# A change to a kernel

A Trainium2 kernel in raw Bass. Each change is traced through the code before it is run; then its result is given, and at the end why.

## The inputs

From the reference program:

~~~python
D_MODEL = 2048
BATCH = 1
SEQ = 256
DEPTH = 2
N_META = 16
N_A = DEPTH // 2
N_B = DEPTH - N_A
HG_KDIM = 128
HG_HEADS = D_MODEL // HG_KDIM
HG_FDIM = HG_HEADS * HG_KDIM
HG_VDIM = D_MODEL // HG_HEADS
CHUNK = 64
FOX_HEADS = 16
FOX_HDIM = D_MODEL // FOX_HEADS
Q_BLOCK = 128
EPS = 1e-6
MASK_VALUE = -1e30
DEPTH_2 = 1
HYENA_WIDTH = 1024
HYENA_ORDER = 2
HYENA_EMB = 33
HYENA_FILTER_HIDDEN = 64
HYENA_FAST_DECAY = 0.3
HYENA_SLOW_DECAY = 1.5
HYENA_TARGET = 1e-2
MLSTM_WIDTH = 1024
MLSTM_HEADS = 4
MLSTM_HEAD_DIM = MLSTM_WIDTH // MLSTM_HEADS
MLSTM_CHUNK = 128
N_MLSTM_GATES = 4 * MLSTM_HEADS
SHORT_CONV = 3
SHORT_CONV_CH = 3 * HYENA_WIDTH + 2 * MLSTM_WIDTH
IN_COLS = SHORT_CONV_CH + 2 * MLSTM_WIDTH + N_MLSTM_GATES + 2 * D_MODEL
FFN_HIDDEN = -(-8 * D_MODEL // (3 * 256)) * 256
RMS_EPS = 1e-6
_drawn_inputs = setup_inputs
def setup_inputs(seed=0):
    out = dict(first_inputs(seed))
    for name, value in second_inputs(seed + 1).items():
        if name != "x":
            out[name + "_2"] = value
    return out
def setup_inputs(seed=0):
    import zlib
    import numpy as np
    out = dict(_drawn_inputs(seed))
    spreads = {}
    factors = {'gamma_lb': 6.844,
     'a_norm': 3.129,
     'a_out_norm': 4.174,
     'kv_norm': 8.0,
     'fox_b_f': 4.451,
     'fox_k_norm': 8.0,
     'b_norm': 8.0,
     'b_q_norm': 8.0,
     'filt_freq1_2': 30.072,
     'filt_freq2_2': 30.968,
     'norm1_w_2': 8.0,
     'w_in_2': 3.483,
     'conv_w_2': 3.466,
     'conv_b_2': 64.0,
     'filt_w1_2': 3.624,
     'filt_b1_2': 4.386,
     'filt_w2_2': 3.616,
     'filt_b2_2': 8.0,
     'filt_w3_2': 3.584,
     'hyena_bias_2': 5.976,
     'mlstm_gate_bias_2': 64.0,
     'w_branch_a_2': 3.52,
     'w_branch_b_2': 64.0,
     'w_out_2': 3.473,
     'norm2_w_2': 64.0,
     'w_gate_up_2': 33.992,
     'w_down_2': 34.008}
    for name, (base, spread) in spreads.items():
        noise = np.random.default_rng([zlib.crc32(name.encode()), seed]).standard_normal(out[name].shape)
        drawn = base * np.exp(spread * noise) if base else spread * noise
        out[name] = jnp.asarray(drawn.astype(out[name].dtype))
    for name, factor in factors.items():
        out[name] = (out[name] * factor).astype(out[name].dtype)
    return out
~~~

## The kernel

This version passes the check below. Parts that the changes do not touch are left out, as marked.

~~~python
from contextlib import ExitStack
import numpy as np
import concourse.bass as bass
from concourse import mybir
F32 = mybir.dt.float32
F32R = mybir.dt.float32r
U32 = mybir.dt.uint32
ALU = mybir.AluOpType
ACT = mybir.ActivationFunctionType
X = mybir.AxisListType.X
P = 128
D = 2048
NT = D // P
META, SEQ = 16, 256
T = META + SEQ
HEADS = 16
# ... lines 17 to 30 left out
COLS = {}
# ... lines 32 to 36 left out
    COLS[_name] = _n
    _n += _w
NPARAM = _n
# ... lines 40 to 44 left out
class Product:
    chunks = 0
# ... lines 47 to 102 left out
        before = self.prologue + sum(a + b for a, b in self.fills[:i])
# ... lines 104 to 111 left out
    Product.chunks, Product.uses = 0, [0, 0]
# ... lines 113 to 129 left out
def program(nc, stream, h_in, params, consts, masks_a, mask_fox, mask_ml, dft, windows, z_pos, w1, w2, w3, gain_f, f_rows, out):
# ... lines 131 to 140 left out
    with ExitStack() as ctx:
        sems = {}
        def S(name):
            if name not in sems:
                sems[name] = ctx.enter_context(nc.semaphore(name))
            return sems[name]
        def sb(stack, name, shape, dt=F32):
            return stack.enter_context(nc.sbuf_tensor(name, shape, dt))
# ... lines 149 to 152 left out
        par = sb(ctx, "par", [P, NPARAM])
# ... lines 154 to 159 left out
        ident = cst[:, 0:128]
        ones = cst[:, 143:144]
        all_ones = ones.to_broadcast([P, P])
        PS = ctx.enter_context(nc.psum_tensor("PS", [P, 8, 512], F32))
# ... lines 164 to 193 left out
        with ExitStack() as ph:
            f_y = sb(ph, "f_y", [P, 2, D])
            f_gain = sb(ph, "f_gain", [P, D])
# ... lines 197 to 199 left out
        x_hi_flat = sb(ctx, "XH", [P, NT * T + 4 * STEP], F32R)
        x_lo_flat = sb(ctx, "XL", [P, NT * T + 4 * STEP], F32R)
        with ExitStack() as ph:
            AQ = sb(ph, "AQ", [P, NT, T])
# ... lines 204 to 216 stand in the diff
            BK = sb(ph, "BK", [P, NT, T])
            BV = sb(ph, "BV", [P, NT, T])
            BQ = sb(ph, "BQ", [P, NT, SEQ])
            BZ = sb(ph, "BZ", [P, NT, SEQ])
# ... lines 221 to 224 left out
            b_gq = sb(ph, "b_gq", [P, NT])
# ... lines 226 to 239 left out
        with ExitStack() as ph:
# ... lines 241 to 243 left out
            with ExitStack() as sub:
                MV = sb(sub, "MV", [P, HT, SEQ])
                QK = sb(sub, "QK", [P, 2 * HT, SEQ])
                ml_m = sb(sub, "ml_m", [P, 2, 2, SEQ])
                dftm = sb(sub, "dftm", [P, 4, 2, P])
# ... lines 249 to 283 left out
        def x_piece(flat, q, n):
            if n == T:
                return flat[:, WIDE + 4 * q * T:WIDE + 4 * (q + 1) * T].rearrange("p (k t) -> p k t", t=T)
            return flat[:, bass.ds(q * (4 * SEQ) + (KICK + STEP), 4 * SEQ)].rearrange("p (k t) -> p k t", t=SEQ)
        def x_parts(flat, q, n):
            whole = x_piece(flat, q, n)
# ... lines 290 to 295 stand in the diff
            return AZ[:, :, :] if g == 0 else AV[:, 4 * g - 4:4 * g, :]
        block = ctx.enter_context(nc.Block())
# ... lines 298 to 318 left out
        def follow(eng, q, chunk, before, parts, mid=lambda: None, at=2, early={}, late={}, ready=0, nth=2):
# ... lines 320 to 344 left out
        def _(sp):
# ... lines 346 to 350 left out
            sp.dma_start(par[:, 0:NT], params[:, 0:NT]).then_inc(S("params_landed"), 16)
# ... lines 352 to 362 left out
            sp.dma_start(par[:, NT:NPARAM], params[:, NT:NPARAM]).then_inc(S("params_landed"), 16)
# ... lines 364 to 369 left out
            for n, (tb, part) in enumerate(((0, 0), (0, 1), (1, 0), (1, 1))):
# ... lines 371 to 374 left out
                cols = slice(1024 * part, 1024 * part + 1024)
                sp.dma_start(out[tb, :, cols], f_y[:, tb, cols]).then_inc(S("stored"), 16)
            sp.wait_ge(S("stored"), 64)
# ... lines 378 to 389 stand in the diff
            gp.dma_start(f_w[:, 1, :], w2).then_inc(S("mlp_landed"), 16)
            gp.wait_ge(S("f_sum"), 2)
            for a, b in ((0, 144), (144, 416)):
                gp.dma_start(f_rows[:, a:b], F_row[:, 1, 0:b - a]).then_inc(S("f_stored"), 16)
            gp.wait_ge(S("f_stored"), 32)
            for h in range(HEADS):
                if h >= 2:
                    gp.wait_ge(S("b_logit"), 2 * (h - 1))
                gp.dma_start(b_G[h % 2][:, :], mask_fox).then_inc(S(f"b_bias{h % 2}"), 16)
                gp.wait_ge(S(f"b_bias{h % 2}"), 32 * (h // 2) + 16)
# ... lines 400 to 411 stand in the diff
                for part in range(2):
                    gp.wait_ge(S("y_k"), 2 * u + part + 1)
                    even, odd = y_EO[:, part, 0, :], y_EO[:, part, 1, :]
                    gp.tensor_tensor(y_K[:, part, 0, :], even, odd, ALU.add).then_inc(S("y_bins"), 1)
                    gp.tensor_tensor(y_K[:, part, 1, :], even, odd, ALU.subtract).then_inc(S("y_bins"), 1)
            filter_bins(0)
            gp.wait_ge(S("y_filt"), 4 * 2)
            gp.dma_start(w3_t[:, :, :], w3[1]).then_inc(S("w3_landed"), 16)
            gp.wait_ge(S("y_windowed"), 2 * 2)
            gp.dma_start(y_win[:, :, :], windows[:, :, 512:1024]).then_inc(S("window_landed"), 16)
# ... lines 422 to 428 stand in the diff
            def hi_part(flat, q, n, src):
                for dst, tiles in x_parts(flat, q, n):
                    ins = act.activation(dst, src[:, tiles, :], ACT.Copy)
                return ins
            def own(ins, name=None, count=None):
                if name is None:
                    n_self[0] += 1
                name, count = name or "act_own", count or n_self[0]
                ins.then_inc(S(name), 1)
                act.wait_ge(S(name), count)
            def chunk(q, p, gg, c):
# ... lines 440 to 442 left out
                act.activation(halves(hi, s, q.tokens, q.shift), raw_halves(s), ACT.Copy).then_inc(hi_ready, 1)
            def prep(k):
                act.wait_ge(landed[k % RING], 16 * (k // RING + 1))
                act.wait_ge(chunk_used, k + 1)
                act.activation(halves(hi, k % RING, tokens_of(k)), raw_halves(k % RING), ACT.Copy).then_inc(hi_ready, 1)
# ... lines 448 to 458 left out
            def squares(q, scratch, tok0, n):
                act.activation(scratch[:, 4 * q:4 * q + 4, 0:n], H[:, 4 * q:4 * q + 4, tok0:tok0 + n],
                               ACT.Square).then_inc(S("squares"), 1)
# ... lines 462 to 482 left out
            def filter_sine(layer):
                act.wait_ge(S("f_arg"), layer + 1)
                own(act.activation(h2_sum[0:FILT, :] if layer else f_t[:, 1, :], f_t[:, 0, :], ACT.Sin), "f_sin", layer + 1)
                if layer:
                    back = slice(FILT, 2 * FILT)
                    act.activation(h2_dif[0:FILT, :], h2_sum[0:FILT, :], ACT.Copy).then_inc(S("h2_ready"), 1)
                    act.activation(h2_sum[back, 1:SEQ], h2_sum[0:FILT, 1:SEQ], ACT.Copy).then_inc(S("h2_ready"), 1)
                    act.activation(h2_dif[back, 1:SEQ], h2_sum[0:FILT, 1:SEQ], ACT.Copy, scale=-1.0).then_inc(S("h2_ready"), 1)
            def a_piece(k):
                def do():
                    act.wait_ge(S("xg_ready"), 4 * k + 4)
                    act.activation(x_piece(x_hi_flat, k, T), AB[:, 4 * k:4 * k + 4, :], ACT.Copy).then_inc(S("xh_ready"), 1)
# ... lines 495 to 497 left out
            def a_opening():
                act.wait_ge(S("w_first"), 16)
                act.wait_ge(chunk_used, 1)
                act.activation(halves(hi, 0, T)[:, 0, :], raw_halves(0)[:, 0, :], ACT.Copy).then_inc(S("first_act"), 1)
                act.wait_ge(S("xg_ready"), 2)
                act.activation(x_piece(x_hi_flat, 0, T)[:, 0:2, :], AB[:, 0:2, :], ACT.Copy).then_inc(S("first_act"), 1)
                act.wait_ge(landed[0], 16)
                act.activation(halves(hi, 0, T)[:, 1, :], raw_halves(0)[:, 1, :], ACT.Copy).then_inc(hi_ready, 1)
                act.wait_ge(S("xg_ready"), 4)
                act.activation(x_piece(x_hi_flat, 0, T)[:, 2:4, :], AB[:, 2:4, :], ACT.Copy).then_inc(S("xh_ready"), 1)
# ... lines 508 to 511 left out
            def a_first_sums():
# ... lines 513 to 515 left out
                act.activation(gam[:, 3:5, :], gam[:, 1:3, :], ACT.Exp).then_inc(S("gam_exp"), 1)
# ... lines 517 to 523 left out
            def with_log(p, gg):
                quarter = 2 * (p - 4) + gg
                act.wait_ge(S("a_forget"), 4 * quarter + 4)
                act.activation(AB[:, 4 * quarter:4 * quarter + 4, :], AF[:, 4 * quarter:4 * quarter + 4, :],
                               ACT.Ln).then_inc(S("a_log"), 1)
            tail = follow(act, q, chunk, lambda: None,
# ... lines 530 to 545 stand in the diff
            def a_silu(g):
                act.wait_ge(S("a_zout"), 4 * g + 4)
                act.activation(a_gates(g), a_gates(g), ACT.Silu).then_inc(S("a_gate"), 1)
            def a_inverse(g):
# ... lines 550 to 552 left out
                act.activation(v, v, ACT.Exp, scale=-0.5).then_inc(S("a_inv"), 1)
# ... lines 554 to 562 left out
            act.wait_ge(S("a_summed"), HEADS)
            own(act.activation(dec[:, :, :], AB[:, :, 15::64], ACT.Exp), "a_decay", 1)
            act.wait_ge(S("a_cleared"), 1)
# ... lines 566 to 571 stand in the diff
            for i in range(HEADS):
                s = i % 2
                if 0 < i < HEADS - 1:
                    a_exps(i + 1)
# ... lines 576 to 585 stand in the diff
                if i >= 2:
                    a_out_copy(i - 2)
# ... lines 588 to 629 left out
            def b_log(n):
# ... lines 631 to 636 left out
                act.activation(b_roots(n // 8, w)[:, n % 8, :], PS[:, b_bank[n], 0:w], ACT.Ln, bias=eps_t[:, :],
                               scale=1.0 / P).then_inc(S("b_log"), 1)
# ... lines 639 to 876 left out
        def _(dve):
            n_self = [0]
            def own(ins, name=None, count=None):
                if name is None:
                    n_self[0] += 1
                name, count = name or "dve_own", count or n_self[0]
                ins.then_inc(S(name), 1)
                dve.wait_ge(S(name), count)
            def own_last(ins):
                n_self[0] += 1
                ins.then_inc(S("dve_own"), 1)
# ... lines 888 to 929 left out
            def input_pieces(name, i, gain, scratch, tok0, n, tail):
                pieces = [input_piece(name, scratch, n, k) for k in range(4)]
                def last():
# ... lines 933 to 1019 left out
            def a_first_sums():
# ... lines 1021 to 1023 left out
                dve.tensor_tensor(gam[:, 1, :], g0, gam[:, 0, :], ALU.subtract).then_inc(S("gam_diff"), 1)
                dve.tensor_tensor(gam[:, 2, :], g1, gam[:, 0, :], ALU.subtract).then_inc(S("gam_diff"), 1)
                dve.wait_ge(S("gam_exp"), 1)
                own(dve.tensor_tensor(gam[:, 0, :], gam[:, 3, :], gam[:, 4, :], ALU.add))
                own(dve.reciprocal(gam[:, 0, :], gam[:, 0, :]))
# ... lines 1029 to 1038 stand in the diff
                if (p, gg) == (0, 0):
                    a_first_sums()
                    a_clear()
                scaled(q, AQ, 0)(p, gg)
            def forget(p, gg):
                quarter = 2 * (p - 4) + gg
# ... lines 1045 to 1117 stand in the diff
                    .then_inc(S("a_zout"), 1)
            def a_finish(g):
# ... lines 1120 to 1130 left out
            for k in range(RING):
                if k == RING - 1:
# ... lines 1133 to 1144 stand in the diff
                if 0 < i < HEADS - 1:
                    a_diffs(i + 1)
                if i:
# ... lines 1148 to 1158 stand in the diff
                if i >= 1:
                    a_states(i - 1)
# ... lines 1161 to 1184 left out
            def b_input():
# ... lines 1186 to 1193 left out
                own(dve.tensor_tensor(F_row[:, 0, :], PS[0:HEADS, 0, 0:T], small[0:HEADS, 1, :], ALU.mult))
                dve.sem_inc(bank_free[0], 1)
# ... lines 1196 to 1203 stand in the diff
                own(dve.scalar_tensor_tensor(out=F_row[:, 4, :], in0=F_row[:, 0, :], scalar=0.0, in1=F_row[:, 3, :],
                                             op0=ALU.min, op1=ALU.subtract))
                own(dve.tensor_tensor_scan(F_row[:, 5, :], ones[0:HEADS, 0:1].to_broadcast([HEADS, T]), F_row[:, 4, :], 0.0,
# ... lines 1207 to 1228 left out
            def b_logits(h):
# ... lines 1230 to 1234 left out
                for i, (a, b) in enumerate(((0, 144), (144, 416))):
                    dve.scalar_tensor_tensor(out=b_L[s][:, a:b], in0=PS[:, 4, a:b],
                                             scalar=b_FQ[:, HEADS * i + h:HEADS * i + h + 1],
                                             in1=b_G[s][:, a:b], op0=ALU.add, op1=ALU.add).then_inc(S("b_logit"), 1)
# ... lines 1239 to 1321 left out
            def conv(dst_tiles, tile0):
                rest = MG[:, 2 * NT - GROUP:2 * NT, :]
                def after(p, gg):
# ... lines 1325 to 1333 left out
                    def col(name, j, k=0):
# ... lines 1335 to 1381 left out
            def mlstm(fill):
                def arguments(n):
# ... lines 1384 to 1387 left out
                    dve.tensor_tensor(m_NM[s][:, :, :], PS[:, 2, 0:SEQ].unsqueeze(1).to_broadcast([P, 2, SEQ]),
                                      ml_m[:, d, :, :], ALU.add).then_inc(S("m_arg"), 1)
# ... lines 1390 to 1409 left out
                def both_ways(h):
                    dve.wait_ge(S("m_fw"), 2 * h + 2)
                    if h:
                        dve.wait_ge(S("m_yt"), h)
                    for tb in range(2):
# ... lines 1415 to 1421 stand in the diff
                    if n == 0:
                        dve.memset(m_VT[:, :, :, 2 * P:2 * P + 1], 1.0).then_inc(S("m_ones"), 1)
# ... lines 1424 to 1439 left out
            def hyena():
                def windowed(u):
                    if u % 2 == 0:
                        dve.wait_ge(S("window_landed"), 16 * (u // 2 + 1))
                    for way, t in enumerate((y_SUM[:, :, :], y_FB[:, 0, :, :])):
# ... lines 1445 to 1447 left out
                        bank = filter_bank[u][way]
                        dve.tensor_tensor(t, PS[:, bank:bank + 2, :], y_win[:, :, :], ALU.mult).then_inc(S("y_windowed"), 1)
# ... lines 1450 to 1461 left out
                def spectra_product(u, part, between=lambda: None):
                    dve.wait_ge(S("y_bins"), 4 * u + 4)
                    cols = slice(SEQ * part, SEQ * part + SEQ)
# ... lines 1465 to 1479 left out
                def gated(u, part):
                    half, o = u // 2, u % 2
# ... lines 1482 to 1589 left out
            def final_last(tb):
                return dve.scalar_tensor_tensor(out=f_y[:, tb, 1536:D], in0=PS[:, 6 + tb, :], scalar=f_rs[:, 2, tb:tb + 1],
                                                in1=f_gain[:, 1536:D], op0=ALU.mult, op1=ALU.mult)
            def final_gain(p, gg):
                g = 2 * p + gg
# ... lines 1595 to 1601 stand in the diff
                    return
                dve.wait_ge(S("f_gained"), 3)
# ... lines 1604 to 1612 left out
        def _(pe):
# ... lines 1614 to 1617 left out
            def product(q, xh=x_hi_flat, xl=x_lo_flat, between={}, pieces=None, opening=False):
                def pair(p, first):
                    for gg in range(2):
                        pe.wait_ge(bank_free[gg], p + (q.use0[gg] + 1))
                        for c in range(q.k_chunks):
# ... lines 1623 to 1628 left out
                            for kk in range(2):
# ... lines 1630 to 1638 left out
                                for j in range(GROUP):
                                    col = slice(128 * j, 128 * j + 128)
# ... lines 1641 to 1652 left out
            def mini(m):
                pe.wait_ge(bank_free[0], m.use0[0] + 1)
                for c in range(2):
                    s = (m.c0 + c) % RING
                    pe.wait_ge(lo_ready, m.c0 + c + RING + 1)
                    for kk in range(8):
                        k = 8 * c + kk
                        col = slice(128 * kk, 128 * kk + 128)
# ... lines 1661 to 1663 left out
            def columns(q, chunk, bank, col0, kks=range(8), pieces=None):
# ... lines 1665 to 1669 left out
                for kk in kks:
# ... lines 1671 to 1673 left out
                    col = slice(128 * kk, 128 * kk + 128)
# ... lines 1675 to 1730 left out
            pe.wait_ge(S("eps_set"), 1)
            for _ in range(7):
# ... lines 1733 to 1783 stand in the diff
                if h >= 1:
                    pe.wait_ge(S("a_var"), h)
                pe.matmul(PS[:, 5, 0:T], all_ones, AF[:, h, :], start=True, stop=True).then_inc(S("a_osum"), 1)
            def a_gate_units(first, n):
                for u in range(first, first + n):
# ... lines 1789 to 1797 left out
            for i in range(HEADS):
                if i >= 2:
# ... lines 1800 to 1805 stand in the diff
                    a_norms(i - 2)
# ... lines 1807 to 1814 left out
            product(prod["kv"], between={6: lambda: squares_sum(1, AB, T), 7: lambda: pe.wait_ge(S("rms_ready"), 2)})
# ... lines 1816 to 1857 left out
            def b_outputs(h):
                vt, pt = b_VT[h % 2], b_PT[h % 2]
# ... lines 1860 to 1990 left out
            def y_spectrum(bank, m, src, bias=()):
                for k in range(2):
                    flat = bias if k == 0 else ()
# ... lines 1994 to 2037 left out
            def branch_column(f):
# ... lines 2039 to 2043 left out
                for k in range(HT):
                    if f == 0 and k % 4 == 0:
                        pe.wait_ge(S("xl_ready"), q.x_ready + k // 4 + 1)
                    col = slice(128 * k, 128 * k + 128)
# ... lines 2048 to 2050 left out
            def y_back(u, part):
# ... lines 2052 to 2054 left out
                for j in (2 * part, 2 * part + 1):
                    for a in range(2):
                        col = SEQ * (j % 2) + 128 * a
                        for i, m in enumerate((sin_i, cos_i)):
                            w = (y_T[:, i, 0, :] if a else y_FB[:, 1, i, :])[:, 128 * j:128 * j + 128]
                            ins = pe.matmul(PS[:, y_back_bank[u] + part, col:col + 128], w,
                                            dftm[:, m, a, :], start=i == 0, stop=i == 1)
# ... lines 2062 to 2068 stand in the diff
            y_filter_sines(0)
            branch_column(0)
# ... lines 2071 to 2087 left out
            pe.wait_ge(S("branch_b"), NT)
# ... lines 2089 to 2102 left out
def constants():
    f = np.float32
# ... lines 2105 to 2115 stand in the diff
    qi = np.arange(P)[:, None]
    fox[:, 0:144] = np.where(np.arange(144)[None] <= META + qi, 0, MASKED)
    fox[:, 144:416] = np.where(np.arange(272)[None] <= META + 128 + qi, 0, MASKED)
# ... lines 2119 to 2128 left out
    dft = np.stack([np.cos(ang), np.sin(ang) * turned, np.cos(ang).T / SEQ, (np.sin(ang) * turned).T / SEQ])
    dft = dft.reshape(4, 2, P, 2, P)
    dft = np.concatenate([dft[:2, :, :, 0], dft[2:, 0].transpose(0, 2, 1, 3)]).transpose(2, 0, 1, 3).astype(f)
# ... lines 2132 to 2140 left out
def lay_out(v):
# ... lines 2142 to 2153 left out
    par = np.zeros((P, NPARAM), np.float32)
# ... lines 2155 to 2157 left out
    for name, key in (("a_norm", "a_norm"), ("a_out_norm", "a_out_norm"), ("kv_norm", "kv_norm"), ("k_norm", "fox_k_norm"),
                      ("b_norm", "b_norm"), ("q_norm", "b_q_norm"), ("norm1", "norm1_w_2"), ("norm2", "norm2_w_2"),
                      ("norm_f", "norm_f_w_2"), ("hyena_bias", "hyena_bias_2"), ("conv_b", "conv_b_2"),
                      ("conv_w", "conv_w_2")):
# ... lines 2162 to 2184 left out
~~~

## The check

Each version is built for the chip and then run in the instruction-level simulator with its race detector on. The run must end, and the outputs must be finite and agree with the reference within bounds. A version can fail by a data race, a semaphore race, a deadlock, NaN or inf, wrong values, a read of memory that it has not written, or a refusal by the build. The simulator fills memory that was never written with NaN and refuses most reads of bytes that still belong to an earlier tile. The race detector takes semaphore waits and drains, with what follows from them, as order. Queue order serves between TensorE's matmuls and transposes, except in the row-tile case below; on another engine it does not order a compute instruction's write after an earlier compute instruction's read, whatever the distance. It also counts as data races, when nothing orders them, two engines on one PSUM bank and 32-partition quadrant, reads included; two matmuls from different row tiles of one tiling mode into one bank and quadrant; and two Pool instructions in which different Q7 cores both read or both write the same 16 partitions, the cores being counted from each operand's start partition. A wait on an engine's compute instruction covers its earlier compute instructions. Most reads of SBUF or PSUM bytes last written under another tensor's name are refused, padding included.

## Change 1, to the kernel above

~~~diff
--- before.py
+++ after.py
@@ -204,13 +204,17 @@
             AF = sb(ph, "AF", [P, NT, T])
             AV = sb(ph, "AV", [P, NT, T])
             AZ = sb(ph, "AZ", [P, 4, T])
-            a_W = [sb(ph, f"a_W{s}", [P, 3, T]) for s in range(2)]
-            a_VT = [sb(ph, f"a_VT{s}", [P, 384]) for s in range(2)]
-            a_KT = [sb(ph, f"a_KT{s}", [P, 512]) for s in range(2)]
-            a_AM = [sb(ph, f"a_AM{s}", [P, T]) for s in range(2)]
-            a_SS = [sb(ph, f"a_SS{s}", [P, 4, 128]) for s in range(2)]
+            a_W = [sb(ph, f"a_W{s}", [P, 960]) for s in range(2)]
+            a_VT = [sb(ph, f"a_VT{s}", [P, SEQ]) for s in range(2)]
+            a_KT = [sb(ph, f"a_KT{s}", [P, 2, 128]) for s in range(2)]
+            a_AM = [sb(ph, f"a_AM{s}", [P, SEQ]) for s in range(2)]
+            a_SS = [sb(ph, f"a_SS{s}", [P, 2, 128]) for s in range(2)]
+            a_MW = sb(ph, "a_MW", [P, 4, HEADS * META])
+            a_MV = sb(ph, "a_MV", [P, HEADS * META])
+            a_MK = sb(ph, "a_MK", [P, 2, 128])
+            a_MA = sb(ph, "a_MA", [P, HEADS * META])
             AB = sb(ph, "AB", [P, NT, T])
-            a_m = sb(ph, "a_m", [P, 2, T])
+            a_m = sb(ph, "a_m", [P, 3, T])
             gam = sb(ph, "gam", [P, 7, NT])
             dec = sb(ph, "dec", [P, HEADS, 5])
         with ExitStack() as ph:
@@ -290,6 +294,16 @@
             if n == T or not isinstance(q, int) or q > 0:
                 return [(whole, slice(0, 4))]
             return [(x_tile(flat, 0, n).unsqueeze(1), slice(0, 1)), (whole[:, 1:4, :], slice(1, 4))]
+        def a_intra_part(h, i):
+            return a_W[h % 2][:, SEQ * i:SEQ * i + SEQ]
+        def a_chunk_keys(h):
+            return a_W[h % 2][:, 512:896].rearrange("p (c t) -> p c t", t=128)[:, :, 0:64]
+        def a_cross_queries(h):
+            return a_W[h % 2][:, 832:960].rearrange("p (c t) -> p c t", c=2)
+        def of_chunks(t, h):
+            return t[:, h, META:].rearrange("p (c t) -> p c t", c=4)
+        def per_head(flat):
+            return flat.rearrange("p (h t) -> p h t", h=HEADS)
         def a_gate(tile):
             return AZ[:, tile, :] if tile < 4 else AV[:, tile - 4, :]
         def a_gates(g):
@@ -378,12 +392,18 @@
         @block.gpsimd
         def _(gp):
             gp.wait_ge(S("h_landed3"), 16)
-            gp.dma_start(a_m[:, :, :], masks_a).then_inc(S("masks_a_landed"), 16)
+            gp.dma_start(a_m[:, :, :], masks_a).then_inc(S("tables_landed"), 16)
+            gp.wait_ge(S("a_decay"), 1)
             for h in range(HEADS):
                 gp.wait_ge(S("a_exp"), 4 * (h + 1))
-                w = a_W[h % 2]
-                gp.tensor_tensor(w[:, 2, :], AF[:, h, :], w[:, 2, :], ALU.mult).then_inc(S("a_state_in"), 1)
-                gp.tensor_tensor(AB[:, h, :], AQ[:, h, :], AB[:, h, :], ALU.mult).then_inc(S("a_state_in"), 1)
+                if h >= 2:
+                    gp.wait_ge(S("a_att"), h - 1)
+                x, queries, exps = a_cross_queries(h), of_chunks(AQ, h), of_chunks(AB, h)
+                gp.tensor_tensor(x, queries[:, 1::2, :], exps[:, 1::2, :], ALU.mult).then_inc(S("a_state_in"), 1)
+                gp.tensor_tensor(exps[:, 0::2, :], queries[:, 0::2, :], exps[:, 0::2, :], ALU.mult).then_inc(S("a_state_in"), 1)
+                gp.wait_ge(S("a_state_in"), 3 * h + 1)
+                gp.tensor_tensor(exps[:, 1::2, :], x, dec[:, h, 1:4:2].unsqueeze(2).to_broadcast([P, 2, 64]), ALU.mult)\
+                    .then_inc(S("a_state_in"), 1)
             gp.wait_ge(S("xl_ready"), x_split["b_in"])
             gp.dma_start(zp[:, :], z_pos).then_inc(S("mlp_landed"), 16)
             gp.dma_start(f_w[0:EMB, 0, :], w1).then_inc(S("mlp_landed"), 16)
@@ -400,12 +420,12 @@
                 gp.dma_start(b_G[h % 2][:, :], f_rows[h:h + 1, :].to_broadcast([P, 416]), accum_op=ALU.add)\
                     .then_inc(S(f"b_bias{h % 2}"), 16)
             gp.wait_ge(S("xl_ready"), x_split["w2"])
-            gp.dma_start(ml_m[:, :, :, :], mask_ml).then_inc(S("mask_ml_landed"), 16)
+            gp.dma_start(ml_m[:, :, :, :], mask_ml).then_inc(S("tables_landed"), 16)
             gp.wait_ge(S("m_vt"), 4)
             gp.dma_start(w3_t[:, :, :], w3[0]).then_inc(S("w3_landed"), 16)
             gp.dma_start(y_win[:, :, :], windows[:, :, 0:512]).then_inc(S("window_landed"), 16)
             gp.wait_ge(S("m_spread"), 2 * MH)
-            gp.dma_start(dftm[:, :, :, :], dft).then_inc(S("dft_landed"), 16)
+            gp.dma_start(dftm[:, :, :, :], dft).then_inc(S("tables_landed"), 16)
             def filter_bins(u):
                 if u:
                     gp.wait_ge(S("y_prod"), u)
@@ -422,7 +442,7 @@
             for u in range(1, 4):
                 filter_bins(u)
             gp.wait_ge(chunk_used, prod["down"].c0 + RING)
-            gp.dma_start(f_gain[:, :], gain_f).then_inc(S("gain_f_landed"), 16)
+            gp.dma_start(f_gain[:, :], gain_f).then_inc(S("tables_landed"), 16)
         @block.scalar
         def _(act):
             n_self = [0]
@@ -530,16 +550,31 @@
                           [(2, first(a_first_sums, through(q, AQ, 0, ACT.Silu, "a_act"))),
                            (2, through(q, AF, 2, ACT.Sigmoid, "a_act")), (2, with_log)], early=a_early, ready=1)
             def a_exps(h):
-                w = a_W[h % 2]
-                act.wait_ge(S("a_diff"), 4 * (h + 1))
-                own(act.activation(w[:, 1, :], w[:, 0, :], ACT.Exp, scale=-1.0), "a_exp", 4 * h + 1)
-                act.activation(w[:, 0, :], w[:, 0, :], ACT.Exp).then_inc(S("a_exp"), 1)
-                act.activation(w[:, 2, :], w[:, 2, :], ACT.Exp).then_inc(S("a_exp"), 1)
-                act.activation(AB[:, h, :], AB[:, h, :], ACT.Exp).then_inc(S("a_exp"), 1)
+                act.wait_ge(S("a_diff"), 2 * (h + 1))
+                w0, keys = a_intra_part(h, 0), a_chunk_keys(h)
+                own(act.activation(a_intra_part(h, 1), w0, ACT.Exp, scale=-1.0), "a_exp", 4 * h + 1)
+                act.activation(w0, w0, ACT.Exp).then_inc(S("a_exp"), 1)
+                act.activation(keys, keys, ACT.Exp).then_inc(S("a_exp"), 1)
+                act.activation(AB[:, h, META:], AB[:, h, META:], ACT.Exp).then_inc(S("a_exp"), 1)
+            def a_meta_exps():
+                act.wait_ge(S("a_meta_dve"), 1)
+                sums = AB[:, :, 0:META]
+                act.activation(per_head(a_MW[:, 0, :]), sums, ACT.Exp).then_inc(S("a_meta_act"), 1)
+                act.activation(per_head(a_MW[:, 1, :]), sums, ACT.Exp, scale=-1.0).then_inc(S("a_meta_act"), 1)
+                act.activation(a_MW[:, 2, :], a_MW[:, 2, :], ACT.Exp).then_inc(S("a_meta_act"), 1)
+                act.activation(per_head(a_MW[:, 3, :]), AV[:, :, 0:META], ACT.Copy).then_inc(S("a_meta_act"), 1)
+            def a_meta_values():
+                act.wait_ge(S("a_meta_pe"), 1)
+                act.activation(a_MV[:, :], PS[:, 7, 0:SEQ], ACT.Copy).then_inc(S("a_meta_act"), 1)
+            def a_meta_out():
+                act.wait_ge(S("a_meta_pe"), 4)
+                o = per_head(PS[:, 7, SEQ:2 * SEQ])
+                act.activation(AF[:, :, 0:META], o, ACT.Square).then_inc(S("a_meta_act"), 1)
+                act.activation(AQ[:, :, 0:META], o, ACT.Copy).then_inc(S("a_meta_act"), 1)
             def a_out_copy(h):
                 act.wait_ge(S("a_o"), h + 1)
-                act.activation(AF[:, h, :], PS[:, 7, 0:T], ACT.Square).then_inc(S("a_oe"), 1)
-                act.activation(AQ[:, h, :], PS[:, 7, 0:T], ACT.Copy).then_inc(S("a_oe"), 1)
+                act.activation(AF[:, h, META:], PS[:, 7, 0:SEQ], ACT.Square).then_inc(S("a_oe"), 1)
+                act.activation(AQ[:, h, META:], PS[:, 7, 0:SEQ], ACT.Copy).then_inc(S("a_oe"), 1)
             def a_variance(h):
                 act.wait_ge(S("a_osum"), h + 1)
                 act.activation(AF[:, h, :], PS[:, 5, 0:T], ACT.Copy).then_inc(S("a_var"), 1)
@@ -566,6 +601,7 @@
             a_exps(0)
             for k in A_PLAN.first_preps[:2]:
                 prep(q.c0 + k)
+            a_meta_exps()
             a_exps(1)
             for k in A_PLAN.first_preps[2:]:
                 prep(q.c0 + k)
@@ -576,10 +612,13 @@
                 act.wait_ge(S("a_vt"), i + 1)
                 if i >= 2:
                     act.wait_ge(S("a_o"), i - 1)
-                act.activation(a_VT[s][:, 0:256], PS[:, 0, 128:384], ACT.Copy).then_inc(S("a_v"), 1)
-                act.activation(a_VT[s][0:16, 256:384], PS[0:16, 0, 0:128], ACT.Copy).then_inc(S("a_v"), 1)
+                act.activation(a_VT[s][:, :], PS[:, 0, 0:SEQ], ACT.Copy).then_inc(S("a_v"), 1)
                 for k in A_PLAN.prepared[i][0]:
                     prep(q.c0 + k)
+                if i == 0:
+                    a_meta_values()
+                if i == 1:
+                    a_meta_out()
                 if i == HEADS - 1:
                     for k in range(2):
                         prep(prod["a_out"].c0 + k)
@@ -1029,10 +1068,8 @@
                 own(dve.tensor_tensor(gam[:, 5, :], gam[:, 3, :], gam[:, 0, :], ALU.mult))
                 own(dve.tensor_scalar(gam[:, 6, :], gam[:, 5, :], -1.0, 1.0, ALU.mult, ALU.add))
             def a_clear():
-                for s in range(2):
-                    own_last(dve.memset(a_AM[s][:, :], 0.0))
-                    own_last(dve.memset(a_KT[s][:, :], 0.0))
-                    own_last(dve.memset(a_VT[s][:, 256:384], 0.0))
+                for t in (*a_AM, a_MA):
+                    own_last(dve.memset(t[:, :], 0.0))
                 own_wait()
                 dve.sem_inc(S("a_cleared"), 1)
             def with_sums(p, gg):
@@ -1045,73 +1082,79 @@
                 hs = range(4 * quarter, 4 * quarter + 4)
                 scaled(prod["a_in"], AV, 4)(p, gg)
                 if quarter == 0:
-                    dve.wait_ge(S("masks_a_landed"), 16)
+                    dve.wait_ge(S("tables_landed"), 16)
                 dve.wait_ge(S("a_act"), 8)
                 for h in hs:
                     dve.tensor_scalar(AF[:, h, :], AF[:, h, :], gam[:, 6, h:h + 1], gam[:, 5, h:h + 1],
                                       ALU.mult, ALU.add).then_inc(S("a_forget"), 1)
                 dve.wait_ge(S("a_log"), quarter + 1)
-                dve.tensor_scalar(AF[:, 4 * quarter:4 * quarter + 4, :], AF[:, 4 * quarter:4 * quarter + 4, :],
-                                  -1.0, 1.0, ALU.mult, ALU.add).then_inc(S("a_keys"), 1)
+                own_last(dve.tensor_scalar(AF[:, 4 * quarter:4 * quarter + 4, :], AF[:, 4 * quarter:4 * quarter + 4, :],
+                                           -1.0, 1.0, ALU.mult, ALU.add))
                 for h in hs:
                     dve.tensor_tensor_scan(AB[:, h, :], a_m[:, 1, :], AB[:, h, :], 0.0, ALU.mult, ALU.add)\
                         .then_inc(S("a_summed"), 1)
             tail = follow(dve, q, chunk, lambda: None, [(2, with_sums), (2, scaled(q, AF, 2)), (2, forget)], early=a_early, ready=1)
             def a_diffs(h):
-                w = a_W[h % 2]
                 if h >= 2:
                     dve.wait_ge(S("a_att"), h - 1)
-                chunks = AB[:, h, META:].rearrange("p (c t) -> p c t", c=4)
+                chunks = of_chunks(AB, h)
                 middle = AB[:, h, META + 31::64].unsqueeze(2).to_broadcast([P, 4, 64])
-                last = AB[:, h, META + 63::64].unsqueeze(2).to_broadcast([P, 4, 64])
-                dve.tensor_tensor(w[:, 0, META:].rearrange("p (c t) -> p c t", c=4), chunks, middle, ALU.subtract)\
+                last = AB[:, h, META + 63:T - 1:64].unsqueeze(2).to_broadcast([P, 3, 64])
+                dve.tensor_tensor(a_intra_part(h, 0).rearrange("p (c t) -> p c t", c=4), chunks, middle, ALU.subtract)\
                     .then_inc(S("a_diff"), 1)
-                dve.tensor_copy(w[:, 0, 0:META], AB[:, h, 0:META]).then_inc(S("a_diff"), 1)
-                dve.tensor_tensor(w[:, 2, META:].rearrange("p (c t) -> p c t", c=4), last, chunks, ALU.subtract)\
-                    .then_inc(S("a_diff"), 1)
-                dve.tensor_tensor(w[:, 2, 0:META], AB[:, h, META - 1:META].to_broadcast([P, META]), AB[:, h, 0:META],
-                                  ALU.subtract).then_inc(S("a_diff"), 1)
+                dve.tensor_tensor(a_chunk_keys(h), last, chunks[:, 0:3, :], ALU.subtract).then_inc(S("a_diff"), 1)
             def a_intra(h):
-                w = a_W[h % 2]
                 dve.wait_ge(S("a_exp"), 4 * (h + 1))
-                dve.tensor_tensor(w[:, 0, :], AQ[:, h, :], w[:, 0, :], ALU.mult).then_inc(S("a_intra"), 1)
-                dve.tensor_tensor(w[:, 1, :], AF[:, h, :], w[:, 1, :], ALU.mult).then_inc(S("a_intra"), 1)
+                w0, w1, keys = a_intra_part(h, 0), a_intra_part(h, 1), a_chunk_keys(h)
+                dve.tensor_tensor(w0, AQ[:, h, META:], w0, ALU.mult).then_inc(S("a_intra"), 1)
+                dve.tensor_tensor(w1, AF[:, h, META:], w1, ALU.mult).then_inc(S("a_intra"), 1)
+                dve.scalar_tensor_tensor(out=a_W[h % 2][:, 576:640], in0=AF[:, h, META:META + 64], scalar=dec[:, h, 2:3],
+                                         in1=keys[:, 0, :], op0=ALU.mult, op1=ALU.mult).then_inc(S("a_keys_in"), 1)
+                dve.wait_ge(S("a_keys_in"), 2 * h + 1)
+                dve.tensor_tensor(keys, of_chunks(AF, h)[:, 0:3, :], keys, ALU.mult).then_inc(S("a_keys_in"), 1)
+            def a_meta_diffs():
+                dve.wait_ge(S("a_summed"), HEADS)
+                dve.tensor_tensor(per_head(a_MW[:, 2, :]), AB[:, :, META - 1:META].to_broadcast([P, HEADS, META]),
+                                  AB[:, :, 0:META], ALU.subtract).then_inc(S("a_meta_dve"), 1)
+                dve.wait_ge(S("a_decay"), 1)
+                own(dve.tensor_tensor(dec[:, :, 4], dec[:, :, 1], dec[:, :, 2], ALU.mult))
+            def a_meta_inputs():
+                dve.wait_ge(S("a_meta_act"), 4)
+                for i, t in enumerate((AQ, AF, AF)):
+                    w = per_head(a_MW[:, i, :])
+                    dve.tensor_tensor(w, t[:, :, 0:META], w, ALU.mult).then_inc(S("a_meta_dve"), 1)
+            def a_meta_copies():
+                dve.wait_ge(S("a_meta_pe"), 3)
+                own(dve.tensor_copy(a_MK[:, :, :], PS[:, 5, 0:SEQ].rearrange("p (g c) -> p g c", g=2)))
+                dve.copy_predicated(a_MA[:, :], a_m[:, 2, 0:SEQ].bitcast(U32), PS[:, 6, 0:SEQ]).then_inc(S("a_meta_dve"), 1)
             causal = a_m[:, 0, :].bitcast(U32)
             def a_key_copy(h):
                 s = h % 2
                 dve.wait_ge(S("a_kt"), h + 1)
                 if h >= 2:
                     dve.wait_ge(S("a_ds"), h - 1)
-                dve.tensor_copy(a_KT[s][0:64, 0:256], PS[0:64, 2, 128:384]).then_inc(S("a_k"), 1)
-                dve.tensor_copy(a_KT[s][64:128, 256:384], PS[64:128, 2, 128:256]).then_inc(S("a_k"), 1)
-                dve.tensor_copy(a_KT[s][0:16, 384:512], PS[0:16, 2, 0:128]).then_inc(S("a_k"), 1)
+                dve.tensor_copy(a_KT[s][:, 0, :], PS[:, 2, 0:128]).then_inc(S("a_k"), 1)
+            def a_meta_key(h):
+                dve.tensor_scalar(a_KT[h % 2][:, 1, :], a_MK[:, h // 8, :], a_m[:, 2, SEQ + h % 8:SEQ + h % 8 + 1], None, ALU.mult)\
+                    .then_inc(S("a_k"), 1)
             def a_masked(h):
                 s = h % 2
                 dve.wait_ge(S("a_att"), h + 1)
                 if h >= 2:
                     dve.wait_ge(S("a_o"), h - 1)
-                dve.copy_predicated(a_AM[s][0:16, 0:16], causal[0:16, 0:16], PS[0:16, 4, 0:16])\
-                    .then_inc(S("a_am"), 1)
-                dve.copy_predicated(a_AM[s][:, 16:T], causal[:, 16:T], PS[:, 4, 16:T])\
-                    .then_inc(S("a_am"), 1)
+                dve.copy_predicated(a_AM[s][:, :], causal[:, 0:SEQ], PS[:, 4, 0:SEQ]).then_inc(S("a_am"), 1)
             def a_states(h):
                 ss = a_SS[h % 2]
                 dve.wait_ge(S("a_ds"), h + 1)
-                if h == 0:
-                    dve.wait_ge(S("a_decay"), 1)
                 if h >= 2:
                     dve.wait_ge(S("a_o"), h - 1)
-                own(dve.tensor_copy(ss[:, 0, :], PS[:, 6, 0:128]), "a_state", 4 * h + 1)
-                for c in range(1, 4):
-                    ins = dve.scalar_tensor_tensor(out=ss[:, c, :], in0=ss[:, c - 1, :], scalar=dec[:, h, c:c + 1],
-                                                   in1=PS[:, 6, 128 * c:128 * c + 128], op0=ALU.mult,
-                                                   op1=ALU.add)
-                    if c < 3:
-                        own(ins, "a_state", 4 * h + c + 1)
-                    else:
-                        ins.then_inc(S("a_state"), 1)
+                own(dve.tensor_copy(ss[:, 0, :], PS[:, 6, 0:128]), "a_state", 2 * h + 1)
+                dve.scalar_tensor_tensor(out=ss[:, 1, :], in0=ss[:, 0, :], scalar=dec[:, h, 4:5], in1=PS[:, 6, 128:SEQ],
+                                         op0=ALU.mult, op1=ALU.add).then_inc(S("a_state"), 1)
             def a_gate_out(tile):
                 dve.wait_ge(chunk_used, q.done(tile))
+                if tile == 4:
+                    dve.wait_ge(S("a_meta_act"), 4)
                 if tile >= 4:
                     dve.wait_ge(S("a_vt"), tile - 3)
                 dve.tensor_tensor(a_gate(tile), PS[:, 1 + 2 * (tile % 2), 0:T], small[:, 1, 0:T], ALU.mult)\
@@ -1133,12 +1176,14 @@
                     tail()
                 prep(q.c0 + k)
             a_diffs(0)
+            a_meta_diffs()
             a_intra(0)
             for tile in A_PLAN.tiles_at(0, 0):
                 a_gate_out(tile)
             for k in A_PLAN.first_preps[:2]:
                 prep(q.c0 + k)
             a_diffs(1)
+            a_meta_inputs()
             for k in A_PLAN.first_preps[2:]:
                 prep(q.c0 + k)
             for i in range(HEADS):
@@ -1148,11 +1193,16 @@
                     for tile in A_PLAN.tiles_at(i, 0):
                         a_gate_out(tile)
                 a_key_copy(i)
+                if i:
+                    a_meta_key(i)
                 a_masked(i)
                 if i + 1 < HEADS:
                     a_intra(i + 1)
                 for k in A_PLAN.prepared[i][0]:
                     prep(q.c0 + k)
+                if i == 0:
+                    a_meta_copies()
+                    a_meta_key(0)
                 if i == HEADS - 1:
                     for k in range(2):
                         prep(prod["a_out"].c0 + k)
@@ -1196,8 +1246,8 @@
                 own(dve.tensor_scalar(F_row[:, 0, :], F_row[:, 0, :], pc("b_f", 0, slice(0, HEADS)), None, ALU.add))
                 dve.scalar_tensor_tensor(out=F_row[:, 1, :], in0=F_row[:, 0, :], scalar=-1.0, in1=F_row[:, 0, :],
                                          op0=ALU.mult, op1=ALU.max).then_inc(S("f_abs"), 1)
-                dve.tensor_scalar(b_gq[:, :], par[:, COLS["q_norm"]:COLS["q_norm"] + NT], float(P) ** -0.5, None, ALU.mult)\
-                    .then_inc(S("b_gq"), 1)
+                own_last(dve.tensor_scalar(b_gq[:, :], par[:, COLS["q_norm"]:COLS["q_norm"] + NT], float(P) ** -0.5, None,
+                                           ALU.mult))
             q = prod["b_in"]
             def b_mid():
                 dve.wait_ge(S("f_ln"), 1)
@@ -1415,7 +1465,7 @@
                         dve.scalar_tensor_tensor(out=m_Y[:, tb, :], in0=PS[:, 6 + tb, 0:2 * P],
                                                  scalar=m_R[:, 2 * h + 1, tb:tb + 1], in1=m_FW[:, tb, :],
                                                  op0=ALU.mult, op1=ALU.add).then_inc(S("m_y"), 1)
-                dve.wait_ge(S("mask_ml_landed"), 16)
+                dve.wait_ge(S("tables_landed"), 32)
                 for n in range(2 * MH + 2):
                     if n < 2 * MH:
                         arguments(n)
@@ -1595,7 +1645,7 @@
                 if g < 3:
                     group_done(dve, prod["down"], p, gg)
                     if g == 0:
-                        dve.wait_ge(S("gain_f_landed"), 16)
+                        dve.wait_ge(S("tables_landed"), 64)
                     dve.tensor_tensor(f_y[:, :, 512 * g:512 * g + 512], PS[:, 2 * g:2 * g + 2, :],
                                       f_gain[:, 512 * g:512 * g + 512].unsqueeze(1).to_broadcast([P, 2, 512]), ALU.mult)\
                         .then_inc(S("f_gained"), 1)
@@ -1733,51 +1783,69 @@
                 pe.matmul(PS[:, 7, 0:SEQ], small[:, 0, 0:P], small[:, 0, 0:SEQ], start=True, stop=True)
             product(prod["a_in"], opening=True, between={6: squares_sum_first, 7: lambda: pe.wait_ge(S("rms_ready"), 1)})
             blocks = ((0, 16, 0), (16, 144, 0), (144, 272, 128))
-            def a_rows(t, blk):
-                return t[:, 128 * ((blk - 1) % 3):128 * ((blk - 1) % 3) + 128]
             q = prod["a_z"]
             def a_turn(h):
                 w = a_W[h % 2]
                 if h >= 1:
-                    pe.wait_ge(S("a_v"), 2 * h)
-                for blk, (a, b, _) in enumerate(blocks):
-                    ins = pe.transpose(PS[0:b - a, 0, 128 * blk:128 * blk + 128], AV[:, h, a:b], ident)
+                    pe.wait_ge(S("a_v"), h)
+                for blk in range(2):
+                    ins = pe.transpose(PS[:, 0, 128 * blk:128 * blk + 128], AV[:, h, META + 128 * blk:META + 128 * blk + 128], ident)
                 ins.then_inc(S("a_vt"), 1)
-                pe.wait_ge(S("a_state_in"), 2 * (h + 1))
-                if h >= 1:
-                    pe.wait_ge(S("a_k"), 3 * h)
-                for blk, (a, b, _) in enumerate(blocks):
-                    ins = pe.transpose(PS[0:b - a, 2, 128 * blk:128 * blk + 128], w[:, 2, a:b], ident)
-                ins.then_inc(S("a_kt"), 1)
                 pe.wait_ge(S("a_intra"), 2 * (h + 1))
                 if h >= 1:
-                    pe.wait_ge(S("a_am"), 2 * h)
-                for blk, (a, b, _) in enumerate(blocks):
-                    ins = pe.matmul(PS[0:b - a, 4, a:b], w[:, 1, a:b], w[:, 0, a:b], start=True, stop=True)
+                    pe.wait_ge(S("a_am"), h)
+                for blk in range(2):
+                    col = slice(128 * blk, 128 * blk + 128)
+                    pe.matmul(PS[:, 4, col], a_intra_part(h, 1)[:, col], a_intra_part(h, 0)[:, col], start=True, stop=True)
+                pe.wait_ge(S("a_keys_in"), 2 * (h + 1))
+                if h >= 1:
+                    pe.wait_ge(S("a_k"), 2 * h)
+                pe.transpose(PS[:, 2, 0:128], w[:, 576:704], ident).then_inc(S("a_kt"), 1)
+                pe.wait_ge(S("a_state_in"), 3 * h + 1)
+                for blk in range(2):
+                    ins = pe.matmul(PS[0:64, 4, 128 * blk + 64:128 * blk + 128], a_chunk_keys(h)[:, 2 * blk, :],
+                                    a_cross_queries(h)[:, blk, :], start=True, stop=True)
                 ins.then_inc(S("a_att"), 1)
+            def a_meta_turn():
+                pe.wait_ge(S("a_meta_dve"), 4)
+                for bank, i in ((7, 3), (5, 2), (6, 1)):
+                    for g in range(2):
+                        col = slice(128 * g, 128 * g + 128)
+                        out, w = PS[:, bank, col], a_MW[:, i, col]
+                        ins = pe.transpose(out, w, ident) if i > 1 else pe.matmul(out, w, a_MW[:, 0, col], start=True, stop=True)
+                    ins.then_inc(S("a_meta_pe"), 1)
+            def a_meta_outputs():
+                pe.wait_ge(S("a_meta_act"), 5)
+                pe.wait_ge(S("a_meta_dve"), 5)
+                for g in range(2):
+                    col = slice(128 * g, 128 * g + 128)
+                    ins = pe.matmul(PS[:, 7, SEQ + 128 * g:SEQ + 128 * g + 128], a_MV[:, col], a_MA[:, col], start=True, stop=True)
+                ins.then_inc(S("a_meta_pe"), 1)
             def a_states(h):
                 kt, vt = a_KT[h % 2], a_VT[h % 2]
-                pe.wait_ge(S("a_k"), 3 * (h + 1))
-                pe.wait_ge(S("a_v"), 2 * (h + 1))
+                pe.wait_ge(S("a_k"), 2 * (h + 1))
+                pe.wait_ge(S("a_v"), h + 1)
+                if h == 0:
+                    pe.wait_ge(S("a_meta_act"), 5)
+                    pe.wait_ge(S("a_meta_dve"), 5)
                 if h >= 1:
-                    pe.wait_ge(S("a_state"), 4 * h)
-                for c, key, blk in ((0, 3, 0), (1, 0, 1), (3, 1, 2), (2, 2, 1)):
-                    ins = pe.matmul(PS[:, 6, 128 * c:128 * c + 128], kt[:, 128 * key:128 * key + 128], a_rows(vt, blk),
-                                    start=True, stop=True)
-                ins.then_inc(S("a_ds"), 1)
+                    pe.wait_ge(S("a_state"), 2 * h)
+                pe.matmul(PS[:, 6, 0:128], kt[:, 1, :], a_MV[:, 128 * (h // 8):128 * (h // 8) + 128], start=True, stop=True)
+                pe.matmul(PS[:, 6, 128:SEQ], kt[:, 0, :], vt[:, 0:128], start=True, stop=True).then_inc(S("a_ds"), 1)
             def a_outputs(h):
                 vt, am, ss = a_VT[h % 2], a_AM[h % 2], a_SS[h % 2]
-                pe.wait_ge(S("a_am"), 2 * (h + 1))
-                pe.wait_ge(S("a_state"), 4 * (h + 1))
+                pe.wait_ge(S("a_am"), h + 1)
+                pe.wait_ge(S("a_state"), 2 * (h + 1))
+                pe.wait_ge(S("a_state_in"), 3 * (h + 1))
                 if h >= 1:
                     pe.wait_ge(S("a_oe"), 2 * h)
-                for blk, (a, b, _) in enumerate(blocks):
-                    ins = pe.matmul(PS[:, 7, a:b], a_rows(vt, blk), am[:, a:b], start=True, stop=blk == 0)
-                    if blk:
-                        for half in range(2):
-                            c = 2 * (blk - 1) + half
-                            cols = slice(a + 64 * half, a + 64 * half + 64)
-                            ins = pe.matmul(PS[:, 7, cols], ss[:, c, :], AB[:, h, cols], start=False, stop=half == 1)
+                else:
+                    pe.wait_ge(S("a_meta_act"), 7)
+                for blk in range(2):
+                    col = slice(128 * blk, 128 * blk + 128)
+                    pe.matmul(PS[:, 7, col], vt[:, col], am[:, col], start=True, stop=False)
+                    ins = pe.matmul(PS[:, 7, col], ss[:, blk, :], AB[:, h, META + 128 * blk:META + 128 * blk + 128],
+                                    start=False, stop=True)
                 ins.then_inc(S("a_o"), 1)
             def a_norms(h):
                 pe.wait_ge(S("a_oe"), 2 * (h + 1))
@@ -1800,6 +1868,10 @@
                     a_outputs(i - 2)
                 a_turn(i)
                 done = a_gate_units(done, A_PLAN.fills[i][0])
+                if i == 0:
+                    a_meta_turn()
+                if i == 1:
+                    a_meta_outputs()
                 if i >= 1:
                     a_states(i - 1)
                 if i >= 2:
@@ -2062,7 +2134,7 @@
                 ins.then_inc(S("y_inv"), 1)
             y_filters(0)
             m_turn(MH - 1)
-            pe.wait_ge(S("dft_landed"), 16)
+            pe.wait_ge(S("tables_landed"), 48)
             y_filter_cosines(0)
             pe.wait_ge(S("m_out"), MH)
             y_turn(0)
@@ -2105,11 +2177,12 @@
     consts = np.zeros((P, 160), f)
     consts[:, 0:128] = np.eye(P)
     consts[:, 128 + 15] = 1
-    masks_a = np.zeros((P, 2, T), f)
+    masks_a = np.zeros((P, 3, T), f)
     s = np.arange(P)[:, None]
     t = np.arange(P)[None]
-    masks_a[:16, 0, 0:16] = (s <= t)[:16, :16]
-    masks_a[:, 0, 16:144] = masks_a[:, 0, 144:272] = (s <= t) & (s // 64 == t // 64)
+    masks_a[:, 0, 0:128] = masks_a[:, 0, 128:256] = s <= t
+    masks_a[:, 2, 0:128] = masks_a[:, 2, 128:256] = (s <= t) & (s // META == t // META)
+    masks_a[:, 2, 256:264] = s // META == np.arange(8)[None]
     masks_a[:, 1] = 1
     masks_a[:, 1, META::64] = 0
     fox = np.zeros((P, 416), f)
~~~

### Trace

1. Hunks in order.
   - Buffers: `a_W` becomes [P,960]; `a_VT`, `a_KT`, `a_AM` and `a_SS` shrink; `a_MW`, `a_MV`, `a_MK`, `a_MA` are new; `a_m` gets a third row.
   - View helpers are added.
   - Pool: three products per head on `a_state_in`, using `dec`. Four table DMAs share `tables_landed`.
   - ACT: `a_exps` is narrowed. Meta exps, values and outputs count on `a_meta_act`. `a_v` counts one per head.
   - DVE: `a_clear`, `a_diffs` (2 per head), `a_intra` with `a_keys_in`, meta work on `a_meta_dve`, `a_k` 2 per head, `a_am` 1, `a_state` 2. Increments of `a_keys` and `b_gq` are replaced by `own_last`.
   - PE: banks 0, 2, 4, 6, 7 are reshaped; meta work uses banks 5, 6, 7 on `a_meta_pe`. Host masks are rebuilt.

2. Space. Old floats: 1632+768+1024+544+1024+544 = 5536. New: 1920+512+512+512+512+1024+256+256+256+816 = 6576. Growth is 4160 bytes per partition. The a-phase block is 69632+4352+26304+448+320 = 101056 bytes. STEP and the persistent tensors are left out, so the total cannot be formed. `AB` moves up by 3072 bytes; its overlap with later tensors also rests on left-out lines.

3. Columns of `a_W`. Intra parts take 0:256 and 256:512. Chunk keys take 512:576, 640:704, 768:832. The copy scaled by `dec[:, h, 2:3]` is 576:640, and cross queries are 832:960. `w[:, 576:704]` is scaled chunk 0 followed by chunk 1, all written. Columns 704:768 are never read. META+63:T-1:64 gives 79, 143, 207, which is three values and matches [P,3,64].

4. Mathematics. `AB` resets at META::64, so `dec` indices 1, 2, 3 are the totals of chunks 0, 1, 2. State 0 is the meta state. State 1 is ss0·dec1·dec2 plus chunk 0 keys·dec2 plus chunk 1 keys. Odd-chunk queries are scaled by `dec[:, h, 1:4:2]`, that is 1 and 3. Scores from chunk 2b to chunk 2b+1 are keys decayed to the chunk's end times exp(AB) queries, written over PS[0:64, 4, 128b+64:128b+128]. The mask s <= t then selects exactly the valid entries. Every factor replacing the old state chain is at most 1. This agrees with the recurrence.

5. Does the overwrite accumulate or race? Both matmuls use K=128, so they share a row tile, and `start=True` overwrites. The Trainium skill (PSUM) says a first matmul clears bits and not data, so the rest of bank 4 keeps its values. PE order serves. `a_att` is incremented last, before DVE reads. Closed.

6. Pool. For h=0: op1 counts 1, op2 counts 2, the wait is 1, op3 counts 3. For h=7 the wait is 22 = 21+1. For h=15 the wait is 46 and the last value is 48. Does op1(h) overwrite `x` while op3(h-2) reads it? The wait at h-1 is 3(h-1)+1, one more than the 3(h-1) that includes op3(h-2); closed. PE's read of `x` is covered by `a_att` >= h-1. The skill's GPSIMD warning concerns different cores; every operand starts at partition 0 and op3 waits anyway. `dec` is covered by `a_decay`. DVE's write of `dec[:, :, 4]` touches bytes Pool does not read.

7. `a_W` reuse on DVE. `a_diffs(h)` waits `a_att` >= h-1; PE had waited `a_intra` and `a_keys_in`, so DVE's own earlier reads are done too. In `a_intra`, the second key product overwrites keys[0] that the first reads; the wait 2h+1 on `a_keys_in` orders them. At h=0, `dec` index 2 is ready because `a_meta_diffs` waited `a_decay`.

8. Meta inputs. DVE counts 1 after the differences; ACT waits 1 and counts 4; DVE waits 4 and reaches 4; PE waits 4. In-place steps on `a_MW` are each across such a wait. The exps of `AB[:, h, META:]` do not touch columns 0:16, and DVE's META-1 is column 15. `AV` meta columns are overwritten first by gate tile 4, guarded by `a_meta_act` >= 4; later tiles follow on DVE.

9. Meta PSUM. PE at i=0 writes bank 7 (count 1), bank 5 (2), bank 6 (3). ACT reads bank 7 after 1; DVE reads 5 and 6 after 3. At i=1 PE waits ACT 5 and DVE 5, then writes bank 7 columns 256:512 (count 4). ACT reads those and reaches 7. `a_outputs(0)` at i=2 waits 7. `a_states(0)` writes bank 6 only after DVE 5. Bank 5 is next used by `a_norms(0)` at i=2. No collision.

10. Meta values. `a_MA` is zeroed in `a_clear`, then filled under a mask of same head and s <= t. `a_MK` rows are selected by mask columns 256..263, inside T=272, giving head h only. Head 15 uses group 1 and column 263. Meta output for 16 heads fills AF and AQ columns 0:16 before `a_norms(0)` sums AF. Earlier meta readers of AF and AQ precede `a_meta_dve` 4, which leads to ACT's write.

11. Counts. `a_k`: h=0 copy and meta key give 2, h=1 gives 4, h=15 gives 32; PE waits 2h before bank 2 and 2(h+1) for states. `a_state` ends at 32, `a_am` and `a_v` at 16. KT reuse waits `a_ds` >= h-1, VT, AM and SS reuse wait `a_o` >= h-1. `a_outputs` waits all of `a_state_in` for its head, so ACT's overwrite of AQ follows Pool's reads.

12. Deadlock? DVE at i=0 stops in `a_meta_copies` for PE's meta turn, which follows fills[0][0]. DVE and ACT have issued prepared[0][0] before that stop. The same position holds at i >= 1, where `a_states(i-1)` waits on PE after fills[i][0]. ACT's `a_meta_out` at i=1 needs PE's outputs, which need ACT 5 and DVE 5 from i=0. No cycle is visible; the plan's numbers are left out.

13. `tables_landed`. DVE takes 16 before the a phase continues. mask_ml waits on a far later `xl_ready`. dft waits `m_spread` 8; `arguments(n)` reads bank 2 each time, so the last spread appears to depend on DVE being past its 32. gain_f waits on chunks of `down`, far behind PE's 48. The skill's DMA page warns about two in-flight DMAs on one semaphore; these appear never to be in flight together.

14. Removed names. `a_keys` and `b_gq` have no printed waiter. `own_last` still counts for DVE's later waits. The old zero pads of `a_KT` and `a_VT` are no longer needed since both are fully written.

15. Weighing. The riskiest new access is the bank 7 meta sequence, closed by `pe.wait_ge(S("a_meta_act"), 7)`; next is Pool's reuse of `x`, closed by the wait of 3h+1. The residual risk is the unseen space total and the moved aliases. The forecast is a pass.

Verdict before the run: it passes the check (chance of passing: 83 in 100).

### Result

The version passed the check. It also gave the right result on a Trainium2 chip.

## Why change 1 passed

A near version failed with a data race:

~~~text
PsumBankConflict: PSUM bank conflict (core 0): PE WRITE(PS) and the earlier Activation READ(PS) both use PSUM bank 0, partitions 0-31, and nothing orders them: the earlier instruction is Activation instruction #142 and engine PE is only synchronized with Activation instructions through #135.
Prior Instruction I-706 : ACT Activation wait:S[a_vt]>=1 out=[dt.float32@a_VT0_set:[[256, 128], [1, 256]]] in=[dt.float32@PS_set:[[4096, 128], [1, 256]], 0, 1, 0] func=ActivationFunctionType.Copy  update:S[a_v]++1
[cut]
~~~

From that version to this one (the hunks that bear on the fault; one other is left out):

~~~diff
--- before.py
+++ after.py
@@ -566,5 +566,5 @@
             def a_meta_values():
                 act.wait_ge(S("a_meta_pe"), 1)
-                act.activation(a_MV[:, :], PS[:, 0, SEQ:2 * SEQ], ACT.Copy).then_inc(S("a_meta_act"), 1)
+                act.activation(a_MV[:, :], PS[:, 7, 0:SEQ], ACT.Copy).then_inc(S("a_meta_act"), 1)
             def a_meta_out():
                 act.wait_ge(S("a_meta_pe"), 4)
@@ -1126,6 +1126,6 @@
             def a_meta_copies():
                 dve.wait_ge(S("a_meta_pe"), 3)
-                own(dve.tensor_copy(a_MK[:, :, :], PS[:, 2, SEQ:2 * SEQ].rearrange("p (g c) -> p g c", g=2)))
-                dve.copy_predicated(a_MA[:, :], a_m[:, 2, 0:SEQ].bitcast(U32), PS[:, 4, SEQ:2 * SEQ]).then_inc(S("a_meta_dve"), 1)
+                own(dve.tensor_copy(a_MK[:, :, :], PS[:, 5, 0:SEQ].rearrange("p (g c) -> p g c", g=2)))
+                dve.copy_predicated(a_MA[:, :], a_m[:, 2, 0:SEQ].bitcast(U32), PS[:, 6, 0:SEQ]).then_inc(S("a_meta_dve"), 1)
             causal = a_m[:, 0, :].bitcast(U32)
             def a_key_copy(h):
@@ -1809,8 +1809,8 @@
             def a_meta_turn():
                 pe.wait_ge(S("a_meta_dve"), 4)
-                for bank, i in ((0, 3), (2, 2), (4, 1)):
+                for bank, i in ((7, 3), (5, 2), (6, 1)):
                     for g in range(2):
                         col = slice(128 * g, 128 * g + 128)
-                        out, w = PS[:, bank, SEQ + 128 * g:SEQ + 128 * g + 128], a_MW[:, i, col]
+                        out, w = PS[:, bank, col], a_MW[:, i, col]
                         ins = pe.transpose(out, w, ident) if i > 1 else pe.matmul(out, w, a_MW[:, 0, col], start=True, stop=True)
                     ins.then_inc(S("a_meta_pe"), 1)
@@ -1828,4 +1828,5 @@
                 if h == 0:
                     pe.wait_ge(S("a_meta_act"), 5)
+                    pe.wait_ge(S("a_meta_dve"), 5)
                 if h >= 1:
                     pe.wait_ge(S("a_state"), 2 * h)
@@ -1839,4 +1840,6 @@
                 if h >= 1:
                     pe.wait_ge(S("a_oe"), 2 * h)
+                else:
+                    pe.wait_ge(S("a_meta_act"), 7)
                 for blk in range(2):
                     col = slice(128 * blk, 128 * blk + 128)
~~~

The most fragile place is `a_meta_turn()`, which PE issues at i = 0 while ACT and DVE are still emptying banks filled by `a_turn(0)`. In this version its products go to `((7, 3), (5, 2), (6, 1))`, banks that `a_turn` does not use.

The near version put them in columns 256:512 of banks 0, 2 and 4. Its message names an ACT Copy reading bank 0, 256 columns, into `a_VT0`, beside a PE write. The PE instruction is unnamed; likely it is the first meta transpose, whose only new wait was `pe.wait_ge(S("a_meta_dve"), 4)`. That orders ACT through `a_meta_exps()` (by inference #135 in the message, which does not name it), not through the later value copy #142. Disjoint columns do not help: the message and the Trainium skill (PSUM) both count a conflict by bank and 32-partition quadrant.

The new banks need guards of their own, and have them. `a_states(0)` overwrites bank 6 after `pe.wait_ge(S("a_meta_dve"), 5)`, which also covers DVE's read of bank 5. `a_meta_outputs` waits for `a_meta_act` 5 before writing bank 7 again, and `a_outputs(0)` waits for 7, which is 4 + 1 + 2. The near version was not run on the chip.

The trace in hindsight. The forecast was right. Step 9 decided it: it followed banks 7, 5 and 6 from the meta writes to their readers and then to the next writers, with ACT count 5, DVE count 5 and ACT count 7. It did not say why banks 0, 2 and 4 would have been unsafe, which the near run shows for bank 0. Step 2 left the space total open, step 12 lacked the plan's numbers, and step 13 relied on left-out waits and "appears". The pass settles space and deadlock, and shows that the simulator found no semaphore race on `tables_landed`. The correct chip result is one run and does not by itself prove every ordering.

To carry over. When a change adds matmuls that borrow spare columns of a PSUM bank, check every other engine's pending access to that whole bank and quadrant. If the work moves to another bank, check the wait before that bank's next writer.
